# A change to a kernel

A Trainium2 kernel in raw Bass. Each change is traced through the code before it is run; then its result is given, and at the end why.

## The inputs

From the reference program:

~~~python
D_MODEL = 1024
BATCH = 1
SEQ = 512
DEPTH = 2
N_A = DEPTH // 2
N_B = DEPTH - N_A
N_HEADS = 16
HEAD_DIM = D_MODEL // N_HEADS
CONV_W = 31
FFN_DIM = 2816
FFN_CONV_W = 3
PLE_DIM = 256
Q_BLOCK = 128
LN_EPS = 1e-5
DN_ALPHA = (2.0 * DEPTH) ** 0.25
DN_BETA = (8.0 * DEPTH) ** -0.25
DEPTH_2 = 1
HEAD_DIM_2 = 64
ROPE_DIM = HEAD_DIM_2 // 4
ROPE_THETA = 500000.0
DIFF_HEADS = 4
DIFF_V_DIM = 2 * HEAD_DIM_2
NSA_HEADS = 8
NSA_KV_HEADS = 2
NSA_GROUP = NSA_HEADS // NSA_KV_HEADS
N_BRANCH = 3
CMP_BLOCK = 32
CMP_STRIDE = 16
CMP_HIDDEN = 4 * HEAD_DIM_2
SEL_BLOCK = 64
SEL_TOP_N = 16
WINDOW = 512
D_FF = 2816
SEL_Q_CHUNK = 64
MIX_WIDTH = DIFF_HEADS * DIFF_V_DIM + NSA_HEADS * HEAD_DIM_2
IN_SIZES = (DIFF_HEADS * 2 * HEAD_DIM_2, DIFF_HEADS * 2 * HEAD_DIM_2, DIFF_HEADS * DIFF_V_DIM,
            NSA_HEADS * HEAD_DIM_2) + (NSA_KV_HEADS * HEAD_DIM_2,) * 6 + (NSA_HEADS * N_BRANCH,)
IN_WIDTH = sum(IN_SIZES)
EPS = 1e-6
NEG_INF = -1e30
FORCE_SCORE = 1e9
def setup_inputs(seed=0):
    out = dict(first_inputs(seed))
    for name, value in second_inputs(seed + 1).items():
        if name != "x":
            out[name + "_2"] = value
    return out
def setup_inputs(seed=0):
    import zlib
    import numpy as np
    out = dict(_drawn_inputs(seed))
    spreads = {}
    factors = {'a_pw1_b': 4.302,
     'a_ln_g': 4.801,
     'a_ln_b': 4.452,
     'ffn_conv_b': 6.452,
     'lambda_k2_2': 40.875,
     'cmp_pe_k_2': 25.554,
     'a_pw2_b': 3.458}
    for name, (base, spread) in spreads.items():
        noise = np.random.default_rng([zlib.crc32(name.encode()), seed]).standard_normal(out[name].shape)
        drawn = base * np.exp(spread * noise) if base else spread * noise
        out[name] = jnp.asarray(drawn.astype(out[name].dtype))
    for name, factor in factors.items():
        out[name] = (out[name] * factor).astype(out[name].dtype)
    return out
~~~

## The kernel

This version passes the check below. Parts that the changes do not touch are left out, as marked.

~~~python
from contextlib import ExitStack
import concourse.bass as bass
from concourse import mybir
F32 = mybir.dt.float32
F32R = mybir.dt.float32r
BF16 = mybir.dt.bfloat16
ACT = mybir.ActivationFunctionType
ALU = mybir.AluOpType
AX_X = mybir.AxisListType.X
P = 128
S = 512
D = 1024
KT = D // P
F = 2816
FT = F // P
CONV_W = 31
# ... lines 17 to 19 left out
QT = S // P
DH = 64
# ... lines 22 to 25 left out
SLOTS = 4
LEAD = SLOTS - 1
# ... lines 28 to 34 left out
COUNTS = [("pw1", 2 * KT), ("pw2", KT)]
# ... lines 36 to 43 left out
CHUNK = {}
NCHUNKS = 0
for _n, _k in COUNTS:
    CHUNK[_n] = NCHUNKS
# ... lines 48 to 73 left out
ITEMS = [("copy", "kc", 0), ("copy", "vc", 0), ("rope", "ks", 0), ("turn", "vs", 0), ("rope", "kw", 0),
# ... lines 75 to 89 left out
BESIDE = [list(range(10 + 3 * _h, 13 + 3 * _h)) if _h < 3 else [19, 20] for _h in range(DIFF_HEADS)]
# ... lines 91 to 99 left out
ROPES = [i for i, it in enumerate(ITEMS) if it[0] == "rope"]
SECONDS = [k for k in USE if k[0] not in ("item",)]
LAMBDA_INIT = 0.2
def build_block(nc, ws, xT, pT, params, consts, rope, w1, out, stop=None):
    with ExitStack() as ctx:
        def sb(name, shape, dt=F32):
            return ctx.enter_context(nc.sbuf_tensor(name, shape, dt))
        def sem(name):
            return ctx.enter_context(nc.semaphore(name))
# ... lines 109 to 114 left out
        xf = sb("xf", [P, KT, S])
        xH = sb("xH", [P, KT, S], F32R)
        xL = sb("xL", [P, KT, S], F32R)
        tmp = sb("tmp", [P, 10, S])
        rstd = sb("rstd", [P, S])
# ... lines 120 to 122 left out
        vturn0 = sb("vturn0", [P, S])
        st = sb("st", [P, 160])
        sq = [tmp[:, 8, :], tmp[:, 9, :]]
# ... lines 126 to 137 left out
        (ropeT, ksT, kwT, vsN, vwN, gN, kcC, vcC, w1b, kcvc, blk_v, hid, hidT) = overlay(common + [
            ("w1b", [P, 2, PAIRS * CMP_HID], F32), ("kcvc", [P, 2, S], F32), ("blk_v", [P, PAIRS, 2, NC], F32),
            ("hid", [P, 2 * CMP_HID], F32), ("hidT", [P, 4, 2 * NC], F32)])
# ... lines 141 to 146 left out
        pre = flat[:, 2560:3584].rearrange("p (a b) -> p a b", a=2)
        rot = flat[:, 3584:4096]
        blk_k = flat[:, 4096:4096 + NC * CMP_BLOCK].rearrange("p (s g c) -> p s g c", s=PAIRS, g=2)
        ps = [ctx.enter_context(nc.psum_tensor(f"ps{i}", [P, 512], F32)) for i in range(8)]
        def pc(name, n=0, w=1):
            return par[:, bass.ds(PCOL[name] + n, w)]
        def cc(name, w=P):
            return con[:, CCOL[name]:CCOL[name] + w]
# ... lines 155 to 160 left out
        chunk_done = sem("chunk_done")
        bank_done = sem("bank_done")
        const_ready = sem("const_ready")
        x_high = sem("x_high")
        x_ready = sem("x_ready")
        src_ready = sem("src_ready")
        mean_ready = sem("mean_ready")
        centered = sem("centered")
        squared = sem("squared")
        sumsq = sem("sumsq")
        log_ready = sem("log_ready")
        rstd_ready = sem("rstd_ready")
        normed = sem("normed")
        affine = sem("affine")
# ... lines 175 to 185 left out
        p_high = sem("p_high")
        p_ready = sem("p_ready")
        ple_sig = sem("ple_sig")
        ple_mul = sem("ple_mul")
# ... lines 190 to 195 stand in the diff
        h_ready = sem("h_ready")
        q_free = sem("q_free")
        qkv_copied = sem("qkv_copied")
        z_ready = sem("z_ready")
# ... lines 200 to 209 left out
        updated = sem("updated")
        w1_loaded = sem("w1_loaded")
        rope_loaded = sem("rope_loaded")
        b7_read = sem("b7_read")
        second_done = sem("second_done")
        roped = sem("roped")
# ... lines 216 to 242 left out
        def fp(ap):
            return ap.bitcast(F32)
        @block.sync
        def _(sp_e):
            for c in range(2):
                sp_e.dma_start(raw[:, c, :], ws[c]).then_inc(raw_loaded[c], 16)
            for k in range(KT):
                sp_e.dma_start(xf[:, k, :], xT[k * P:k * P + P, :]).then_inc(x_loaded[k], 16)
            for c in range(2, SLOTS):
                sp_e.dma_start(raw[:, c, :], ws[c]).then_inc(raw_loaded[c], 16)
            def load(t, j):
                c = t * SLOTS + j
                sp_e.wait_ge(chunk_done, c - SLOTS + 1)
# ... lines 256 to 262 left out
            for n in range(KT):
                sp_e.wait_ge(updated, 16 + n + 1)
                sp_e.dma_start(out[n * P:n * P + P, :], xf[:, n, :]).then_inc(out_done, 16)
            sp_e.wait_ge(out_done, 16 * KT)
        @block.gpsimd
        def _(pool):
            def split(t, j):
                pool.wait_ge(high_ready, t * SLOTS + (j + 1))
                pool.tensor_tensor(wL[:, j, :], raw[:, j, :], fp(wH[:, j, :]), ALU.subtract).then_inc(low_ready, 1)
            for j in range(SLOTS):
                split(0, j)
            with pool.Fori(1, NCHUNKS // SLOTS) as t:
                for j in range(SLOTS):
                    split(t, j)
            for j in range(NCHUNKS % SLOTS):
# ... lines 278 to 283 stand in the diff
                                          "ff2_pre"])}
        XH = {n: i for i, n in enumerate(["in", "mix0", "ffn0", "mix1", "ff1_pre", "mix_pre", "mixer", "ff2_pre"])}
        NUNITS = DIFF_HEADS + NSA_HEADS
        SRC = {n: i for i, n in enumerate(["conf", "mix0", "ffn0", "mix1", "ffn1", "ff1_post", "mix_post",
                                           "ff2_post"])}
        @block.tensor
        def _(pe):
            def three(bank, w, rh, rl, start, stop, c=None):
                slot, cols = w
                pe.matmul(bank, wH[:, slot, cols], rh, start=start, stop=False)
                pe.matmul(bank, wH[:, slot, cols], rl, start=False, stop=False)
                return pe.matmul(bank, wL[:, slot, cols], rh, start=False, stop=stop)
            def tile_product(bank, c, slot, rH=xH, rL=xL):
                pe.wait_ge(low_ready, c + 1)
                for k in range(KT):
# ... lines 299 to 305 stand in the diff
                    cols = slice(k * P, k * P + P)
                    for i, b in enumerate((b0, b1)):
# ... lines 308 to 313 stand in the diff
                    pe.wait_ge(low_ready, c0 + k + 1)
                    pe.wait_ge(ready, ready_base + k + 1)
                    slot = (c0 + j) % SLOTS
                    rh = rH[:, bass.ds(k, 1), :].rearrange("p o t -> p (o t)")
# ... lines 318 to 324 left out
                    mm.then_inc(chunk_done, 1)
# ... lines 326 to 333 left out
                    one_k(k, k, last=k == nk - 1)
            def mean_product(name, src):
                i = SRC[name]
                for n in range(KT):
# ... lines 338 to 363 stand in the diff
                with pe.Fori(1, FT // 2) as t:
                    for j in range(2):
                        gate_and_up(t * 2 + j, j, t * 4 + (c0 + 2 * j))
                def banks_free(n):
                    if n == 0:
                        pe.wait_ge(h_made, 24 * inst + 24)
                full_product(f"down{inst}", FT, hH, hL, h_ready, FT * inst, banks_free)
            def ple(layer, xname):
                pe.wait_ge(p_ready, layer + 1)
                pe.wait_ge(rstd_ready, NORM[xname] + 1)
                c0 = CHUNK[f"ple{layer}"]
                first_pair(ps[0][:], ps[1][:], c0, xname)
                for i, (kind, n) in enumerate(PLE_ORDER[2:]):
# ... lines 377 to 389 left out
                    mm.then_inc(chunk_done, 1)
# ... lines 391 to 421 left out
            c0 = CHUNK["qkv"]
# ... lines 423 to 488 left out
            mean_product("mix1", xf)
            sumsq_product("mix1", 1)
            ple(1, "mix1")
# ... lines 492 to 501 stand in the diff
                pe.wait_ge(b7_read, USE["item", i])
                tile_product(ps[7][:], c0 + i, (c0 + i) % SLOTS)
            def second_step(i):
                kind = ITEMS[i][0]
                pe.wait_ge(b7_read, USE["second", i])
                if kind == "rope":
                    mm = pe.matmul(ps[7][:], cc("perm"), pre[:, ROPES.index(i) % 2, :], start=True, stop=True)
                else:
                    for t in range(QT):
                        mm = pe.transpose(ps[7][:, t * P:t * P + P], vturn0[:, t * P:t * P + P], cc("ident"))
                mm.then_inc(second_done, 1)
# ... lines 513 to 519 stand in the diff
                pe.matmul(ps[3 + i][:], cc("swap"), kcvc[:, i, :], start=True, stop=True).then_inc(swapped, 1)
            for i in range(3, 7):
                item(i)
# ... lines 523 to 611 left out
            for h in range(DIFF_HEADS):
                j = h % 2
                beside = BESIDE[h]
# ... lines 615 to 635 left out
            for j in range(4):
                for g in range(2):
# ... lines 638 to 653 left out
                    pe.wait_ge(b7_read, USE["cmp_turn", j, g])
# ... lines 655 to 667 left out
            for n in range(KT):
                for qt in range(QT):
                    mm = pe.transpose(ps[n][:, qt * P:qt * P + P], oN[:, qt, n * P:n * P + P], cc("ident"))
                mm.then_inc(o_turned, 1)
# ... lines 672 to 678 stand in the diff
        def _(act):
            def load_p(layer):
                act.dma_start(pf[:], pT[layer].rearrange("(k p) t -> p k t", p=P)).then_inc(p_loaded, 16)
# ... lines 682 to 684 left out
            def high(c, t=0):
                act.wait_ge(raw_loaded[c % SLOTS], t * 16 + 16 * (c // SLOTS + 1))
                act.activation(wH[:, c % SLOTS, :], raw[:, c % SLOTS, :], ACT.Copy).then_inc(high_ready, 1)
            def high_after(c, t=0):
                act.wait_ge(chunk_done, t * SLOTS + (c + 1))
                high(c + LEAD, t)
            def highs(name, upto=None):
                c0, n = CHUNK[name], upto or dict(COUNTS)[name]
                n = min(n, NCHUNKS - LEAD - c0)
                with act.Fori(0, n // SLOTS) as t:
                    for j in range(SLOTS):
# ... lines 696 to 706 stand in the diff
            act.activation(maskCB, cc("maskC"), ACT.Copy).then_inc(const_ready, 1)
# ... lines 708 to 725 stand in the diff
            def layer_norm(name, src, g, b):
                li = LNORM.index(name)
                if name == "mix0":
# ... lines 729 to 731 left out
                act.preload_act_table_set("natural_log_exp_and_others")
                squares(name, src, centered, 8 * li)
                inverse_std(name, 1, 0)
# ... lines 735 to 761 stand in the diff
                for i, (kind, n) in enumerate(PLE_ORDER):
                    act.wait_ge(chunk_done, c0 + i + 1)
                    if kind == "gate":
                        if n >= 4:
                            act.wait_ge(ple_free, KT * layer + n - 3)
                        act.activation(tmp[:, n % 4, :], ps[n % 4][:], ACT.Sigmoid).then_inc(ple_sig, 1)
                    high_after(c0 + i)
            def p_parts(layer):
                act.wait_ge(p_loaded, 16 * layer + 16)
                for k in range(2):
                    act.activation(pH[:, k, :], pf[:, k, :], ACT.Copy).then_inc(p_high, 1)
            def ffn(inst):
                c0 = CHUNK[f"gateup{inst}"]
                act.preload_act_table(ACT.Silu)
                with act.Fori(0, FT // 2) as t:
# ... lines 777 to 791 stand in the diff
                                       ACT.Copy).then_inc(h_high, 1)
                highs(f"down{inst}")
            act.preload_act_table(ACT.Sigmoid)
            with act.Fori(0, KT // 2) as t:
                for j in range(2):
                    act.wait_ge(conv_done, t * 2 + (j + 1))
                    for tap in range(PE_TAPS):
                        act.activation(diag[:, j, tap, :], cc("ident"), ACT.Copy,
                                       scale=pc("dw_w", t * (2 * CONV_W) + (CONV_W * j + tap))).then_inc(diag_ready, 1)
                    high_after(2 * j, t)
                    act.wait_ge(glu_banks_free, t * 2 + (j + 1))
                    act.activation(sq[j], ps[2 * j][:], ACT.Sigmoid, bias=pc("pw1_bg", t * 2 + j)).then_inc(glu_sig, 1)
# ... lines 804 to 810 left out
            def copy_qkv(p, j, which):
                act.wait_ge(chunk_done, CHUNK["qkv"] + 3 * p + which + 1)
                b = 6 if p == 0 and which == 1 else 7
                if which == 0:
                    act.activation(qT[:, j, :], ps[7][:], ACT.Copy, scale=DH ** -0.5).then_inc(qkv_copied, 1)
                elif which == 1:
                    act.activation(kT[:, j, :], ps[b][:], ACT.Copy).then_inc(qkv_copied, 1)
                else:
                    act.activation(vT[:], ps[7][:], ACT.Copy).then_inc(qkv_copied, 1)
# ... lines 820 to 822 left out
            def copy_values(p, j):
                act.wait_ge(vt_ready, p + 1)
                act.activation(vN[:, j, :, :].rearrange("p a b -> p (a b)"), ps[7][:], ACT.Copy).then_inc(qkv_copied, 1)
                act.wait_ge(qkv_copied, p * 4 + 4)
                act.sem_inc(q_free, 1)
            def softplus_log(p, h, first):
# ... lines 829 to 834 left out
                act.activation(lg[:, h, :], lg[:, h, :], ACT.Exp, scale=-1.0).then_inc(e_ready, 1)
                act.wait_ge(e_ready, p * 2 + (h + 1))
                act.activation(lg[:, h, :], lg[:, h, :], ACT.Ln, bias=1.0).then_inc(ln_ready, 1)
# ... lines 838 to 866 left out
            act.wait_ge(m_ready, KT)
            load_p(1)
            layer_norm("mix1", xf, "mix_g1", "mix_b1")
# ... lines 870 to 923 stand in the diff
            act.wait_ge(lam_steps, 2)
            act.activation(st[:, 130:132], st[:, 128:130], ACT.Exp).then_inc(lam_steps, 1)
            act.wait_ge(hid_psum, 1)
            act.activation(hid[0:2 * NC, :], ps[5][0:2 * NC, :], ACT.Gelu_apprx_tanh).then_inc(hid_ready, 1)
            item(7)
            act.wait_ge(hid_psum, 2)
            act.activation(hidT[:].rearrange("p k c -> p (k c)"), ps[3][:, 0:8 * NC], ACT.Copy).then_inc(hid_ready, 1)
            item(8)
            act.wait_ge(hid_psum, 3)
            act.activation(vcC[0:NC, :], ps[5][0:NC, 0:P], ACT.Copy).then_inc(hid_ready, 1)
            act.activation(kcC[:, 0:NC], ps[4][:, 0:NC], ACT.Copy).then_inc(hid_ready, 1)
            item(9)
            def exps(u, m):
                act.wait_ge(max_ready, 8 * u + 4 * m + 4)
                for t in range(QT):
                    qt = QT - 1 - t
                    o, f = TILE_COL[t], TILE_OFF[t]
                    act.activation(prob[:, m, f:f + TILE_W[t]], ps[3 * m + TILE_BANK[t]][:, o:o + TILE_W[t]], ACT.Exp,
                                   bias=st[:, 4 * m + qt:4 * m + qt + 1],
                                   accum_out=st[:, 8 + 4 * m + qt:9 + 4 * m + qt]).then_inc(p_exp, 1)
            def copy_turned(m, n):
                act.wait_ge(turned, n)
                for b, off, w in BANKS3:
                    act.activation(AT[:, m, off:off + w], ps[3 * m + b][:, 0:w], ACT.Copy).then_inc(at_ready, 1)
            def copy_output(u):
                act.wait_ge(o_ready, u + 1)
                if u < DIFF_HEADS:
                    act.activation(oN[:, :, u * P:u * P + P], ps[6][:].rearrange("p (q d) -> p q d", q=QT), ACT.Copy)\
                        .then_inc(o_copied, 1)
                else:
                    c = DIFF_HEADS * P + (u - DIFF_HEADS) * DH
                    act.activation(oN[:, :, c:c + DH], ps[6][:, 0:QT * DH].rearrange("p (q d) -> p q d", q=QT),
# ... lines 956 to 971 stand in the diff
            for j in range(4):
                act.wait_ge(cmp_steps, 4 * j + 3)
                act.activation(pc_n[:], pc_n[:], ACT.Exp).then_inc(cmp_exp, 1)
                for g in range(2):
# ... lines 976 to 983 left out
                    act.wait_ge(second_done, SECONDS.index(("cmp_turn", j, g)) + 1)
                    act.activation(pcT[0:NC, :, :].rearrange("p q d -> p (q d)"), ps[7][0:NC, :], ACT.Copy)\
                        .then_inc(b7_read, 1)
# ... lines 987 to 989 left out
            act.activation(st[:, 48:64], st[:, 32:48], ACT.Sqrt, scale=1.0 / P, bias=cc("eps", 2)[:, 1:2])\
                .then_inc(head_std, 1)
            for n in range(KT):
                act.wait_ge(o_turned, n + 1)
                act.activation(xH[:, n, :], ps[n][:], ACT.Copy, scale=pc("subln") if n < DIFF_HEADS else 1.0)\
# ... lines 995 to 1001 stand in the diff
        def _(dve):
            def low_part(n):
                dve.tensor_tensor(xL[:, n, :], xf[:, n, :], fp(xH[:, n, :]), ALU.subtract).then_inc(x_ready, 1)
            dve.memset(gpad[:, :, 0:CONV_W - 1], 0.0).then_inc(glu_pad, 1)
            dve.wait_ge(in_loaded, 32)
            for n in range(KT):
                dve.wait_ge(x_high, n + 1)
                low_part(n)
            dve.sem_inc(glu_banks_free, 2)
            def take_banks(name, fn):
                for n in range(KT):
                    if n < 7:
                        dve.wait_ge(bank_done, 7 * FULL[name] + n + 1)
                    else:
                        dve.wait_ge(chunk_done, CHUNK[name] + dict(COUNTS)[name])
# ... lines 1017 to 1023 stand in the diff
                        dve.scalar_tensor_tensor(dst[:, n, :], src[:, n, :], pc(g, n), rstd[:], ALU.mult,
                                                 ALU.mult).then_inc(normed, 1)
                    elif n < KT:
# ... lines 1027 to 1032 stand in the diff
                li = LNORM.index(name)
                dve.wait_ge(mean_ready, li + 1)
                for n in range(KT):
# ... lines 1036 to 1050 stand in the diff
                    i = dve.tensor_tensor(pL[:, k, :], pf[:, k, :], fp(pH[:, k, :]), ALU.subtract)
                    if k == 1:
                        i.then_inc(p_ready, 1)
            def ple_tiles(layer):
                for n in range(KT):
                    dve.wait_ge(ple_sig, KT * layer + n + 1)
                    dve.wait_ge(chunk_done, CHUNK[f"ple{layer}"] + PLE_ORDER.index(("proj", n // 4)) + 1)
                    g_n = tmp[:, n % 4, :]
                    dve.tensor_tensor(g_n, ps[4 + n % 4][:], g_n, ALU.mult).then_inc(ple_mul, 1)
                    if n == 0:
                        dve.wait_ge(affine, 16 * LNORM.index(f"mix{layer}") + 16)
                    dve.wait_ge(ple_mul, KT * layer + n + 1)
                    dve.scalar_tensor_tensor(xf[:, n, :], xf[:, n, :], ALPHA, g_n, ALU.mult, ALU.add)\
                        .then_inc(ple_free, 1)
                dve.wait_ge(ple_free, KT * layer + KT)
# ... lines 1066 to 1071 stand in the diff
                        if inst < 2:
                            dve.wait_ge(tap2, t * 2 + (FT * inst + j + 1))
                            for tap in (1, 0):
                                back = FCONV_W - 1 - tap
                                dve.scalar_tensor_tensor(tmp[:, j, back:S], ps[2 * j][:, 0:S - back],
                                                         pc(f"fcw{inst}", f * FCONV_W + tap), tmp[:, j, back:S],
# ... lines 1078 to 1083 stand in the diff
                        dve.wait_ge(h_high, t * 2 + (FT * inst + j + 1))
                        dve.tensor_tensor(hL[:, bass.ds(f, 1), :].rearrange("p o t -> p (o t)"), tmp[:, 2 + j, :],
                                          fp(hH[:, bass.ds(f, 1), :].rearrange("p o t -> p (o t)")), ALU.subtract)\
                            .then_inc(h_ready, 1)
            dve.wait_ge(glu_pad, 1)
            dve.sem_inc(conv_free, 2)
            with dve.Fori(0, KT // 2) as t:
                for j in range(2):
# ... lines 1092 to 1094 left out
                    dve.wait_ge(chunk_done, t * 4 + (2 * j + 2))
                    dve.scalar_tensor_tensor(gpad[:, j, CONV_W - 1:], ps[2 * j + 1][:], pc("pw1_ba", n), sq[j],
                                             ALU.add, ALU.mult).then_inc(glu_banks_free, 1)
                    dve.wait_ge(glu_banks_free, t * 2 + (j + 3))
                    for tap in range(PE_TAPS, CONV_W):
                        i = tap - PE_TAPS
                        w = pc("dw_w", n * CONV_W + tap)
                        dst = (conv, rstd[:])[i % 2]
# ... lines 1103 to 1114 left out
                    dve.tensor_tensor(conv, conv, rstd[:], ALU.add).then_inc(taps, 1)
# ... lines 1116 to 1121 left out
            for n in range(KT):
                dve.tensor_scalar(xf[:, n, :], xf[:, n, :], ALPHA, pc("pw2_b", n), ALU.mult, ALU.add).then_inc(res_scaled, 1)
# ... lines 1124 to 1131 left out
            dve.wait_ge(affine, 16 * LNORM.index("ffn0") + 16)
            for n in range(KT):
                dve.tensor_scalar(xf[:, n, :], xf[:, n, :], ALPHA, None, ALU.mult).then_inc(res_scaled, 1)
            def softplus(p, h):
                dve.wait_ge(ln_ready, p * 2 + (h + 1))
                for b, off, w in BANKS3:
                    dve.scalar_tensor_tensor(sp[:, h, off:off + w], ps[3 * h + b][:, 0:w], 0.0, lg[:, h, off:off + w],
                                             ALU.max, ALU.add).then_inc(sp_ready, 1)
            def pair(p):
# ... lines 1141 to 1144 left out
                dve.tensor_tensor(mL[:, m, :].rearrange("p o t -> p (o t)"), ps[6][:],
                                  fp(mH[:, m, :].rearrange("p o t -> p (o t)")), ALU.subtract).then_inc(m_ready, 1)
# ... lines 1147 to 1151 left out
            layer_norm("mix1", xf)
            ple_tiles(1)
            ffn(1)
            take_banks("down1", add_residual)
# ... lines 1156 to 1187 stand in the diff
                    blk = (blk_k, blk_v)[i]
                    for odd in range(2):
                        r = slice(DH * odd, DH * odd + DH)
                        for g in range(2):
                            src = kcvc[r, i, :] if g == odd else ps[3 + i][r, :]
                            src = src.rearrange("p (c s two) -> p s c two", s=8, two=2)
                            for half in range(2):
                                pe_ = par[r, PCOL[("pe_k", "pe_v")[i]] + 8 * half:][:, 0:8]\
                                    .unsqueeze(2).broadcast_to([DH, 8, NC])
                                ins = dve.tensor_tensor(blk[r, 8 * half:8 * half + 8, g, :],
                                                        src[:, :, half:half + NC, odd], pe_, ALU.add)
                    ins.then_inc(blocks_ready, 1)
                elif kind == "rope":
                    r = ROPES.index(i)
                    dst = {"ks": ksT[:], "kw": kwT[:], "dq": dqT[:, h % 2, :], "dk": dkT[:, h % 2, :],
                           "nq": nqT[:, h % 2, :]}[name]
                    if r == 0:
                        dve.wait_ge(rope_loaded, 16)
                    else:
                        dve.wait_ge(roped, r)
                    dve.wait_ge(second_done, SECONDS.index(("second", i)) + 1)
                    dve.tensor_tensor(rot, ps[7][:], ropeT[:, 1, :], ALU.mult).then_inc(b7_read, 1)
                    dve.tensor_tensor(pre[:, r % 2, :], pre[:, r % 2, :], ropeT[:, 0, :], ALU.mult)\
                        .then_inc(rot_ready, 1)
# ... lines 1212 to 1218 stand in the diff
                                     ALU.subtract).then_inc(lam_steps, 1)
            for i in range(7, 10):
                item(i)
            def maxima(u, m):
# ... lines 1223 to 1228 left out
            for h in range(DIFF_HEADS):
# ... lines 1230 to 1242 left out
                dve.tensor_scalar(st[:, 24:28], st[:, 20:24], st[:, 132:133], None, ALU.mult).then_inc(coef_ready, 1)
# ... lines 1244 to 1257 left out
            def compressed_maxima(j):
                dve.wait_ge(second_done, SECONDS.index(("cmp_scores", j)) + 1)
                cadd = cc("cadd", QT * NC).rearrange("p (q c) -> p q c", q=QT)
                base = 4 * j
# ... lines 1262 to 1272 left out
            def compressed_weights(j):
# ... lines 1274 to 1280 left out
                for g in range(2):
                    gate = gN[:, :, 3 * (4 * g + j)]
# ... lines 1283 to 1294 left out
            for j in range(4):
                for g in range(2):
# ... lines 1297 to 1313 left out
                    for m in range(2):
                        for t in range(QT):
                            qt = QT - 1 - t
                            f = slice(TILE_OFF[t], TILE_OFF[t] + TILE_W[t])
                            dve.tensor_scalar(prob[:, m, f], prob[:, m, f], st[:, 24 + 4 * m + qt:25 + 4 * m + qt],
                                              None, ALU.mult).then_inc(p_ready2, 1)
# ... lines 1320 to 1335 left out
            dve.tensor_reduce(st[:, 32:48], flat[:, 0:QT * DIFF_HEADS * P].rearrange("p (a d) -> p a d", d=P), AX_X,
                              ALU.add).then_inc(head_sq, 1)
# ... lines 1338 to 1345 left out
            for n in range(KT):
                dve.wait_ge(x_high, 8 * XH["mixer"] + n + 1)
                if n < DIFF_HEADS:
                    dve.scalar_tensor_tensor(xL[:, n, :], ps[n][:], pc("subln"), fp(xH[:, n, :]), ALU.mult,
                                             ALU.subtract).then_inc(x_ready, 1)
# ... lines 1351 to 1361 stand in the diff
    a = {k: np.asarray(v) for k, v in inputs.items()}
    def by_output(w):
        n = w.shape[1] // P
        return w.reshape(KT, P, n, P).transpose(2, 1, 0, 3).reshape(n, P, KT * P)
# ... lines 1366 to 1372 left out
    dq, dk, dv, nq, kc, vc, ks, vs, kw, vw, gl = [w_in[:, at[i]:at[i + 1]] for i in range(11)]
    nq = nq.reshape(D, 2, 4, DH).transpose(0, 2, 1, 3).reshape(D, 512)
# ... lines 1375 to 1440 left out
    for base in (0, DH):
# ... lines 1442 to 1461 left out
~~~

## The check

Each version is built for the chip and then run in the instruction-level simulator with its race detector on. The run must end, and the outputs must be finite and agree with the reference within bounds. A version can fail by a data race, a semaphore race, a deadlock, NaN or inf, wrong values, a read of memory that it has not written, or a refusal by the build. The simulator fills memory that was never written with NaN and refuses most reads of bytes that still belong to an earlier tile. The race detector takes semaphore waits and drains, with what follows from them, as order. Queue order serves between TensorE's matmuls and transposes, except in the row-tile case below; on another engine it does not order a compute instruction's write after an earlier compute instruction's read, whatever the distance. It also counts as data races, when nothing orders them, two engines on one PSUM bank and 32-partition quadrant, reads included; two matmuls from different row tiles of one tiling mode into one bank and quadrant; and two Pool instructions in which different Q7 cores both read or both write the same 16 partitions, the cores being counted from each operand's start partition. A wait on an engine's compute instruction covers its earlier compute instructions. Most reads of SBUF or PSUM bytes last written under another tensor's name are refused, padding included.

## Change 1, to the kernel above

~~~diff
--- before.py
+++ after.py
@@ -190,6 +190,7 @@
         ple_free = sem("ple_free")
         tap2 = sem("tap2")
         tap10 = sem("tap10")
+        gate_scaled = sem("gate_scaled")
         gate_act = sem("gate_act")
         h_made = sem("h_made")
         h_high = sem("h_high")
@@ -278,6 +279,7 @@
                 split(NCHUNKS // SLOTS, j)
         NORM = {n: i for i, n in enumerate(["conf", "mix0", "ffn0", "mix1", "ffn1", "ff1_pre", "ff1_post",
                                             "mix_pre", "mix_post", "ff2_pre", "ff2_post"])}
+        DIVIDING = {n: len([m for m in list(NORM)[:i] if not m.endswith("pre")]) for n, i in NORM.items()}
         LNORM = ["conf", "mix0", "ffn0", "mix1", "ffn1"]
         FULL = {n: i for i, n in enumerate(["pw2", "down0", "wo", "down1", "down2", "wout", "down3"])}
         XV = {n: i for i, n in enumerate(["in", "mix0", "ffn0", "mix1", "ff1_pre", "mix_pre", "mixer",
@@ -299,7 +301,7 @@
                     mm = three(bank, (slot, slice(k * P, k * P + P)), rH[:, k, :], rL[:, k, :],
                                k == 0, k == KT - 1)
                 mm.then_inc(chunk_done, 1)
-            def first_pair(b0, b1, c, xname):
+            def first_pair(b0, b1, c, xname, norm=None):
                 pe.wait_ge(low_ready, c + 2)
                 for k in range(KT):
                     pe.wait_ge(x_ready, 8 * XV[xname] + k + 1)
@@ -308,6 +310,8 @@
                         mm = three(b, ((c + i) % SLOTS, cols), xH[:, k, :], xL[:, k, :], k == 0, k == KT - 1)
                         if k == KT - 1:
                             mm.then_inc(chunk_done, 1)
+                    if norm:
+                        one_square(norm, k, 5)
             def full_product(name, nk, rH, rL, ready, ready_base, banks_free):
                 c0 = CHUNK[name]
                 def one_k(k, j, first=False, last=False):
@@ -338,26 +342,24 @@
                     pe.wait_ge(src_ready, 8 * i + n + 1)
                     mm = pe.matmul(ps[0][:], cc("mean"), src[:, n, :], start=n == 0, stop=n == KT - 1)
                 mm.then_inc(mean_ready, 1)
+            def one_square(name, n, bank):
+                pe.wait_ge(squared, 8 * NORM[name] + n + 1)
+                pe.matmul(ps[bank][:], cc("mean"), sq[n % 2], start=n == 0, stop=n == KT - 1).then_inc(sumsq, 1)
             def sumsq_product(name, bank):
-                i = NORM[name]
                 if name.endswith("post"):
                     pe.wait_ge(src_ready, 8 * SRC[name] + 2)
                 for n in range(KT):
-                    pe.wait_ge(squared, 8 * i + n + 1)
-                    pe.matmul(ps[bank][:], cc("mean"), sq[n % 2], start=n == 0, stop=n == KT - 1)\
-                        .then_inc(sumsq, 1)
-            def x_wait(name):
-                pe.wait_ge(x_ready, 8 * XV[name] + 8)
+                    one_square(name, n, bank)
             def ffn(inst, xname, ple_tiles=0):
                 c0 = CHUNK[f"gateup{inst}"]
                 def gate_and_up(f, j, c):
                     pe.wait_ge(h_made, f + (24 * inst + 1))
                     tile_product(ps[2 * j][:], c, (c0 + 2 * j) % SLOTS)
                     tile_product(ps[2 * j + 1][:], c + 1, (c0 + 2 * j + 1) % SLOTS)
-                pe.wait_ge(h_made, 24 * inst + 1)
                 if ple_tiles:
+                    pe.wait_ge(h_made, 24 * inst + 1)
                     pe.wait_ge(ple_sig, ple_tiles - 2)
-                first_pair(ps[0][:], ps[1][:], c0, xname)
+                first_pair(ps[0][:], ps[1][:], c0, xname, xname if inst >= 2 else None)
                 if ple_tiles:
                     pe.wait_ge(ple_sig, ple_tiles)
                 gate_and_up(1, 1, c0 + 2)
@@ -492,10 +494,8 @@
             ffn(1, "mix1", 2 * KT)
             mean_product("ffn1", xf)
             sumsq_product("ffn1", 1)
-            sumsq_product("ff1_pre", 2)
             ffn(2, "ff1_pre")
             sumsq_product("ff1_post", 1)
-            sumsq_product("mix_pre", 2)
             c0 = CHUNK["hybrid"]
             q_of = {"dq": dqT, "nq": nqT}
             def project_item(i):
@@ -513,7 +513,7 @@
             def item(i):
                 project_item(i)
                 second_step(i)
-            first_pair(ps[7][:], ps[6][:], c0, "mix_pre")
+            first_pair(ps[7][:], ps[6][:], c0, "mix_pre", "mix_pre")
             item(2)
             for i in range(2):
                 pe.wait_ge(b7_read, USE["item", i] + 1)
@@ -672,7 +672,6 @@
             full_product("wout", KT, xH, xL, x_ready, 8 * XV["mixer"],
                          lambda n: pe.wait_ge(x_ready, 8 * XV["mixer"] + n + 1))
             sumsq_product("mix_post", 1)
-            sumsq_product("ff2_pre", 2)
             ffn(3, "ff2_pre")
             sumsq_product("ff2_post", 1)
         @block.scalar
@@ -696,11 +695,13 @@
                         high_after(c0 + j, t)
                 for j in range(n // SLOTS * SLOTS, n):
                     high_after(c0 + j)
-            for c in range(LEAD):
+            for c in range(2):
                 high(c)
             for n in range(KT):
                 act.wait_ge(x_loaded[n], 16)
                 act.activation(xH[:, n, :], xf[:, n, :], ACT.Copy).then_inc(x_high, 1)
+            for c in range(2, LEAD):
+                high(c)
             act.wait_ge(in_loaded, 32)
             act.activation(identB, cc("ident"), ACT.Copy).then_inc(const_ready, 1)
             act.activation(maskSB, cc("maskS"), ACT.Copy).then_inc(const_ready, 1)
@@ -708,18 +709,23 @@
             for n, f in (("ff1_post", 0.5), ("ff2_post", 0.5), ("subln", 1.0 - LAMBDA_INIT)):
                 w = dict(PARAMS)[n]
                 act.activation(pc(n, 0, w), pc(n, 0, w), ACT.Copy, scale=f).then_inc(const_ready, 1)
-            def squares(name, src, ready, base, step=1):
+            def one_square(name, n, src):
                 i = NORM[name]
+                if 8 * i + n - 1 > 0:
+                    act.wait_ge(sumsq, 8 * i + n - 1)
+                act.activation(sq[n % 2], src[:, n, :], ACT.Square).then_inc(squared, 1)
+            def squares(name, src, ready, base):
                 for n in range(KT):
-                    act.wait_ge(ready, base + step * (n + 1))
-                    if 8 * i + n - 1 > 0:
-                        act.wait_ge(sumsq, 8 * i + n - 1)
-                    act.activation(sq[n % 2], src[:, n, :], ACT.Square).then_inc(squared, 1)
+                    act.wait_ge(ready, base + (n + 1))
+                    one_square(name, n, src)
+            def square_and_high(name, n):
+                one_square(name, n, xf)
+                act.activation(xH[:, n, :], xf[:, n, :], ACT.Copy, scale=pc(name, n)).then_inc(x_high, 1)
             def inverse_std(name, bank, eps):
                 i = NORM[name]
                 act.wait_ge(sumsq, 8 * i + 8)
-                if i:
-                    act.wait_ge(normed, 8 * i)
+                if DIVIDING[name]:
+                    act.wait_ge(normed, 8 * DIVIDING[name])
                 act.activation(rstd[:], ps[bank][:], ACT.Ln, bias=cc("eps", 2)[:, eps:eps + 1]).then_inc(log_ready, 1)
                 act.wait_ge(log_ready, i + 1)
                 act.activation(rstd[:], rstd[:], ACT.Exp, scale=-0.5).then_inc(rstd_ready, 1)
@@ -735,27 +741,30 @@
                 if name == "conf":
                     act.preload_act_table(ACT.Silu)
                 for n in range(KT + 2):
-                    if name[:4] == "conf" or name == "ffn1":
-                        if n >= KT:
-                            continue
-                    else:
+                    if name == "ffn1":
                         if n < KT:
-                            act.wait_ge(normed, 8 * NORM[name] + n + 1)
+                            act.wait_ge(normed, 8 * DIVIDING[name] + n + 1)
+                            act.activation(src[:, n, :], src[:, n, :], ACT.Identity, bias=pc(b, n))\
+                                .then_inc(affine, 2)
+                        if 1 <= n <= KT:
+                            act.wait_ge(affine, 16 * li + 2 * n)
+                            square_and_high("ff1_pre", n - 1)
+                        continue
+                    if name != "conf":
+                        if n < KT:
+                            act.wait_ge(normed, 8 * DIVIDING[name] + n + 1)
                             act.activation(xH[:, n, :], src[:, n, :], ACT.Identity, bias=pc(b, n)).then_inc(x_high, 1)
                         if n >= 2:
                             act.wait_ge(x_ready, 8 * XV[name] + n - 1)
                             act.activation(src[:, n - 2, :], src[:, n - 2, :], ACT.Identity, bias=pc(b, n - 2))\
                                 .then_inc(affine, 2)
                         continue
-                    act.wait_ge(normed, 8 * NORM[name] + n + 1)
-                    if name == "conf":
+                    if n < KT:
+                        act.wait_ge(normed, n + 1)
                         act.activation(src[:, n, :], src[:, n, :], ACT.Silu, scale=pc(g, n), bias=pc(b, n))\
                             .then_inc(affine, 1)
                         act.wait_ge(affine, 2 * n + 1)
                         act.activation(cH[:, n, :], src[:, n, :], ACT.Copy).then_inc(affine, 1)
-                    elif name == "ffn1":
-                        act.activation(src[:, n, :], src[:, n, :], ACT.Identity, scale=pc(g, n), bias=pc(b, n))\
-                            .then_inc(affine, 2)
             def ple(layer):
                 c0 = CHUNK[f"ple{layer}"]
                 act.preload_act_table(ACT.Sigmoid)
@@ -777,15 +786,16 @@
                     for j in range(2):
                         f = t * 2 + j
                         high_after(c0 + 2 * j, t)
-                        act.wait_ge(h_made, t * 2 + (24 * inst + j + 1))
                         if inst < 2:
+                            act.wait_ge(h_made, t * 2 + (24 * inst + j + 1))
                             act.activation(tmp[:, j, :], ps[2 * j][:], ACT.Identity,
                                            scale=pc(f"fcw{inst}", f * FCONV_W + 2), bias=pc(f"fcb{inst}", f))\
                                 .then_inc(tap2, 1)
                             act.wait_ge(tap10, t * 4 + (2 * FT * inst + 2 * j + 2))
                             act.activation(tmp[:, j, :], tmp[:, j, :], ACT.Silu).then_inc(gate_act, 1)
                         else:
-                            act.activation(tmp[:, j, :], ps[2 * j][:], ACT.Silu).then_inc(gate_act, 1)
+                            act.wait_ge(gate_scaled, t * 2 + (FT * (inst - 2) + j + 1))
+                            act.activation(tmp[:, j, :], tmp[:, j, :], ACT.Silu).then_inc(gate_act, 1)
                         high_after(c0 + 2 * j + 1, t)
                         act.wait_ge(h_made, t * 2 + (24 * inst + 2 + j + 1))
                         act.activation(hH[:, bass.ds(f, 1), :].rearrange("p o t -> p (o t)"), tmp[:, 2 + j, :],
@@ -870,54 +880,37 @@
             ple(1)
             ffn(1)
             layer_norm("ffn1", xf, "ffn_g1", "ffn_b1")
-            def pre_norm(name, ready, base, step=1):
-                act.preload_act_table_set("natural_log_exp_and_others")
-                squares(name, xf, ready, base, step)
-                inverse_std(name, 2, 1)
+            def pre_norm(name, base):
                 for n in range(KT):
-                    act.wait_ge(normed, 8 * NORM[name] + n + 1)
-                    act.activation(xH[:, n, :], tmp[:, n, :], ACT.Copy, scale=pc(name, n)).then_inc(x_high, 1)
+                    act.wait_ge(updated, base + n + 1)
+                    square_and_high(name, n)
+                inverse_std(name, 5, 1)
             def post_norm(name):
                 act.preload_act_table_set("natural_log_exp_and_others")
                 squares(name, tmp, src_ready, 8 * SRC[name])
                 inverse_std(name, 1, 1)
-            pre_norm("ff1_pre", affine, 64, 2)
+            inverse_std("ff1_pre", 5, 1)
             ffn(2)
             act.wait_ge(chunk_done, CHUNK["down2"] + FT)
             act.dma_start(ropeT[:].rearrange("p a t -> p (a t)"), rope).then_inc(rope_loaded, 16)
             for kv in range(2):
                 act.dma_start(w1b[:, kv, :], w1[kv]).then_inc(w1_loaded, 16)
             post_norm("ff1_post")
-            pre_norm("mix_pre", updated, 0)
+            pre_norm("mix_pre", 0)
             c0 = CHUNK["hybrid"]
-            def take_item(i):
-                kind, name, h = ITEMS[i]
-                act.wait_ge(chunk_done, c0 + i + 1)
-                if kind == "copy":
-                    act.activation(kcvc[:, i, :], ps[7 - i][:], ACT.Copy).then_inc(b7_read, 1)
-                elif kind == "rope":
-                    r = ROPES.index(i)
-                    if r >= 2:
-                        act.wait_ge(roped, r - 1)
-                    act.activation(pre[:, r % 2, :], ps[7][:], ACT.Copy,
-                                   scale=DH ** -0.5 if name in ("dq", "nq") else 1.0).then_inc(b7_read, 1)
-                else:
-                    act.activation(vturn0[:], ps[7][:], ACT.Sigmoid if kind == "gate" else ACT.Copy)\
-                        .then_inc(b7_read, 1)
-                high_after(c0 + i)
             def take_second(i):
                 kind, name, h = ITEMS[i]
                 if kind in ("turn", "gate"):
                     act.wait_ge(second_done, SECONDS.index(("second", i)) + 1)
                     if kind == "gate":
-                        act.activation(gN[:], ps[7][:].rearrange("p (q g) -> p q g", q=QT)[:, :, 0:24], ACT.Copy)\
+                        act.activation(gN[:], ps[7][:].rearrange("p (q g) -> p q g", q=QT)[:, :, 0:24], ACT.Sigmoid)\
                             .then_inc(b7_read, 1)
                     else:
                         dst = {"vs": vsN[:], "vw": vwN[:], "dv": dvN[:, h % 2, :, :]}[name]
                         act.activation(dst, ps[7][:].rearrange("p (q g) -> p q g", q=QT), ACT.Copy)\
                             .then_inc(b7_read, 1)
             def item(i):
-                take_item(i)
+                high_after(c0 + i)
                 take_second(i)
             for i in range(7):
                 item(i)
@@ -956,16 +949,16 @@
                                    ACT.Copy).then_inc(o_copied, 1)
             for h in range(DIFF_HEADS):
                 beside = BESIDE[h]
-                take_item(beside[0])
+                high_after(c0 + beside[0])
                 if h:
                     act.wait_ge(turned, h)
                 exps(h, 0)
                 exps(h, 1)
-                take_item(beside[1])
+                high_after(c0 + beside[1])
                 if h:
                     copy_output(h - 1)
                 for i in beside[2:]:
-                    take_item(i)
+                    high_after(c0 + i)
                 copy_turned(0, h + 1)
                 for i in beside[2:]:
                     take_second(i)
@@ -995,7 +988,7 @@
                     .then_inc(x_high, 1)
             highs("wout")
             post_norm("mix_post")
-            pre_norm("ff2_pre", updated, 8)
+            pre_norm("ff2_pre", 8)
             ffn(3)
             post_norm("ff2_post")
         @block.vector
@@ -1017,7 +1010,7 @@
                     fn(n)
             def add_residual(n):
                 dve.tensor_tensor(xf[:, n, :], ps[n][:], xf[:, n, :], ALU.add).then_inc(src_ready, 1)
-            def normalise(name, dst, src, finish, lag=1, g=None):
+            def normalise(name, dst, src, finish, lag, g=None):
                 dve.wait_ge(rstd_ready, NORM[name] + 1)
                 for n in range(KT + lag):
                     if n < KT and g:
@@ -1027,6 +1020,10 @@
                         dve.tensor_tensor(dst[:, n, :], src[:, n, :], rstd[:], ALU.mult).then_inc(normed, 1)
                     if n >= lag:
                         finish(n - lag)
+            def pre_low(name, n):
+                dve.wait_ge(x_high, 8 * XH[name] + n + 1)
+                dve.scalar_tensor_tensor(xL[:, n, :], xf[:, n, :], pc(name, n), fp(xH[:, n, :]), ALU.mult,
+                                         ALU.subtract).then_inc(x_ready, 1)
             def layer_norm(name, src, g=None, b=None):
                 if name != "conf":
                     g, b = f"{name[:3]}_g{name[3]}", f"{name[:3]}_b{name[3]}"
@@ -1036,15 +1033,15 @@
                     dve.tensor_tensor(src[:, n, :], src[:, n, :], ps[0][:], ALU.subtract).then_inc(centered, 1)
                 def finish(n):
                     if name == "ffn1":
-                        return
-                    if name == "conf":
+                        pre_low("ff1_pre", n)
+                    elif name == "conf":
                         dve.wait_ge(affine, 2 * n + 2)
                         dve.tensor_tensor(cL[:, n, :], src[:, n, :], fp(cH[:, n, :]), ALU.subtract).then_inc(c_ready, 1)
                     else:
                         dve.wait_ge(x_high, 8 * XH[name] + n + 1)
                         dve.scalar_tensor_tensor(xL[:, n, :], src[:, n, :], pc(b, n), fp(xH[:, n, :]), ALU.add,
                                                  ALU.subtract).then_inc(x_ready, 1)
-                normalise(name, src, src, finish, 2, g if name not in ("conf", "ffn1") else None)
+                normalise(name, src, src, finish, 3 if name == "ffn1" else 2, g)
             def ple(layer):
                 for k in range(2):
                     dve.wait_ge(p_high, 2 * layer + k + 1)
@@ -1066,6 +1063,8 @@
             def ffn(inst):
                 c0 = CHUNK[f"gateup{inst}"]
                 dve.sem_inc(h_made, 2)
+                if inst >= 2:
+                    dve.wait_ge(rstd_ready, NORM[("ff1_pre", "ff2_pre")[inst - 2]] + 1)
                 with dve.Fori(0, FT // 2) as t:
                     for j in range(2):
                         f = t * 2 + j
@@ -1078,6 +1077,10 @@
                                                          ALU.mult, ALU.add).then_inc(tap10, 1)
                                 if tap == 1:
                                     dve.wait_ge(tap10, t * 4 + (2 * FT * inst + 2 * j + 1))
+                        else:
+                            dve.wait_ge(chunk_done, t * 4 + (c0 + 2 * j + 1))
+                            dve.wait_ge(h_made, t * 2 + (24 * inst + j + 1))
+                            dve.tensor_tensor(tmp[:, j, :], ps[2 * j][:], rstd[:], ALU.mult).then_inc(gate_scaled, 1)
                         dve.wait_ge(gate_act, t * 2 + (FT * inst + j + 1))
                         dve.wait_ge(chunk_done, t * 4 + (c0 + 2 * j + 2))
                         dve.tensor_tensor(tmp[:, 2 + j, :], ps[2 * j + 1][:], tmp[:, j, :], ALU.mult).then_inc(h_made, 1)
@@ -1156,32 +1159,44 @@
             layer_norm("ffn1", xf)
             def copy_product(n):
                 dve.tensor_copy(tmp[:, n, :], ps[n][:]).then_inc(src_ready, 1)
-            def pre_norm(name):
-                def finish(n):
-                    dve.wait_ge(x_high, 8 * XH[name] + n + 1)
-                    dve.scalar_tensor_tensor(xL[:, n, :], tmp[:, n, :], pc(name, n), fp(xH[:, n, :]), ALU.mult,
-                                             ALU.subtract).then_inc(x_ready, 1)
-                normalise(name, tmp, xf, finish, 2)
-            def post_norm(name):
-                def finish(n):
-                    dve.wait_ge(normed, 8 * NORM[name] + n + 1)
-                    dve.scalar_tensor_tensor(xf[:, n, :], tmp[:, n, :], pc(name, n), xf[:, n, :], ALU.mult, ALU.add)\
-                        .then_inc(updated, 1)
-                normalise(name, tmp, tmp, finish, 1)
-            dve.wait_ge(affine, 80)
-            pre_norm("ff1_pre")
+            def scale_product(n):
+                dve.tensor_tensor(tmp[:, n, :], ps[n][:], rstd[:], ALU.mult).then_inc(src_ready, 1)
+            def post_norm(name, following=None):
+                dve.wait_ge(rstd_ready, NORM[name] + 1)
+                for n in range(KT + 3):
+                    if n < KT:
+                        dve.tensor_tensor(tmp[:, n, :], tmp[:, n, :], rstd[:], ALU.mult).then_inc(normed, 1)
+                    if 1 <= n <= KT:
+                        dve.wait_ge(normed, 8 * DIVIDING[name] + n)
+                        dve.scalar_tensor_tensor(xf[:, n - 1, :], tmp[:, n - 1, :], pc(name, n - 1), xf[:, n - 1, :],
+                                                 ALU.mult, ALU.add).then_inc(updated, 1)
+                    if n >= 3 and following:
+                        pre_low(following, n - 3)
             ffn(2)
-            take_banks("down2", copy_product)
-            post_norm("ff1_post")
-            dve.wait_ge(updated, 8)
-            pre_norm("mix_pre")
+            take_banks("down2", scale_product)
+            post_norm("ff1_post", "mix_pre")
+            dve.wait_ge(rstd_ready, NORM["mix_pre"] + 1)
             lam = pc("lams", 0, 4 * DH).rearrange("p (a b d) -> p a b d", a=2, b=2)
             dve.tensor_tensor(st[:, 0:2 * DH].rearrange("p (a d) -> p a d", a=2), lam[:, :, 0, :], lam[:, :, 1, :],
                               ALU.mult).then_inc(lam_steps, 1)
             dve.wait_ge(lam_steps, 1)
             dve.tensor_reduce(st[:, 128:130], st[:, 0:2 * DH].rearrange("p (a d) -> p a d", a=2), AX_X, ALU.add)\
                 .then_inc(lam_steps, 1)
-            def item(i):
+            hybrid0 = CHUNK["hybrid"]
+            def take_item(i):
+                kind, name, h = ITEMS[i]
+                dve.wait_ge(chunk_done, hybrid0 + i + 1)
+                if kind == "copy":
+                    dve.tensor_tensor(kcvc[:, i, :], ps[7 - i][:], rstd[:], ALU.mult).then_inc(b7_read, 1)
+                elif kind == "rope":
+                    r = ROPES.index(i)
+                    if r >= 2:
+                        dve.wait_ge(roped, r - 1)
+                    dve.scalar_tensor_tensor(pre[:, r % 2, :], ps[7][:], DH ** -0.5 if name in ("dq", "nq") else 1.0,
+                                             rstd[:], ALU.mult, ALU.mult).then_inc(b7_read, 1)
+                else:
+                    dve.tensor_tensor(vturn0[:], ps[7][:], rstd[:], ALU.mult).then_inc(b7_read, 1)
+            def finish_item(i):
                 kind, name, h = ITEMS[i]
                 if kind == "copy":
                     dve.wait_ge(swapped, i + 1)
@@ -1212,7 +1227,15 @@
                     dve.wait_ge(rot_ready, r + 1)
                     dve.wait_ge(b7_read, USE["second", i] + 1)
                     dve.tensor_tensor(dst, pre[:, r % 2, :], rot, ALU.add).then_inc(roped, 1)
-            for i in (2, 0, 1, 3, 4, 5, 6):
+            def item(i):
+                take_item(i)
+                finish_item(i)
+            take_item(0)
+            take_item(1)
+            item(2)
+            finish_item(0)
+            finish_item(1)
+            for i in range(3, 7):
                 item(i)
             dve.wait_ge(lam_steps, 3)
             dve.scalar_tensor_tensor(st[:, 132:133], st[:, 131:132], -LAMBDA_INIT, st[:, 130:131], ALU.add,
@@ -1351,11 +1374,9 @@
                 else:
                     dve.tensor_tensor(xL[:, n, :], ps[n][:], fp(xH[:, n, :]), ALU.subtract).then_inc(x_ready, 1)
             take_banks("wout", copy_product)
-            post_norm("mix_post")
-            dve.wait_ge(updated, 16)
-            pre_norm("ff2_pre")
+            post_norm("mix_post", "ff2_pre")
             ffn(3)
-            take_banks("down3", copy_product)
+            take_banks("down3", scale_product)
             post_norm("ff2_post")
 def lay_out(inputs):
     import numpy as np
~~~

### Trace

1. Inventory, in diff order.
 - New semaphore `gate_scaled`; new table `DIVIDING`.
 - PE: `first_pair` gains `norm`, interleaving `one_square` into bank 5. `ffn` drops its `h_made` wait for inst 2 and 3. Separate pre-norm sums (bank 2) and `x_wait` go.
 - ACT: `high(2)` moves behind the xH copies; `square_and_high` writes sq and xH from unnormalised xf. `inverse_std` waits on `DIVIDING`, `layer_norm("ffn1")` is merged with ff1_pre, and silu reads tmp after `gate_scaled`. `take_item` is removed, and the gate sigmoid moves behind the transpose.
 - DVE: `pre_low`, gate scaling, `scale_product`, fused `post_norm`, `take_item` into kcvc, pre and vturn0, new item order.

2. Algebra. Is a factor of rstd lost? xH+xL = xf·g, and rstd is one value per token, equal on all partitions. Gate: `ps[2 * j]*rstd`, then silu. Up stays unscaled, so h lacks one rstd, and `scale_product` multiplies down2 and down3 by it. wout keeps `copy_product`, because hybrid items are scaled in `take_item`. The gate item is scaled, transposed, then given `ACT.Sigmoid`; a transpose commutes with an elementwise function. ffn1's g moves to DVE `normalise(..., g)` and ACT adds only the bias. Values agree.

3. `DIVIDING`: conf..ffn1 give 0..4; ff1_pre 5, ff1_post 5, mix_pre 6, mix_post 6, ff2_pre 7, ff2_post 7. `normed` rises only in the five layer norms and three post norms. `inverse_std("ff1_pre")` waits 40, mix_pre 48, ff2_pre 56: each is the total reached by the previous rstd reader. ff1_post also waits only 40, yet gate scaling and `scale_product` read rstd later. Its squares wait `src_ready` up to n=7, raised by `scale_product(7)`, which covers those reads. For mix_post the same wait on `copy_product` covers DVE's `take_item` reads.

4. Does the ffn1/ff1_pre interleave lock? DVE lag is 3: iteration 3 raises normed 4, then `pre_low(0)`. ACT n=1 writes affine 1, then square and xH 0. n=2: square 1 waits sumsq 40, already met. n=3: after normed 4, square 2 waits sumsq 41, needing PE `one_square(0)`, which follows x_ready 1, from `pre_low(0)`, which needs x_high 1: done at n=1. Middle, n=5: square 4 waits sumsq 43, from `pre_low(2)` at DVE iteration 5, needing x_high 3 from ACT n=3. At n=8, square 7 waits sumsq 46, needing `pre_low(5)` at DVE iteration 8 and x_high 6 from ACT n=6. Runs through. sq[n%2] is overwritten only after the sum of n-2. The affine wait 64+2n covers tile n-1.

5. Weights for `first_pair`: it waits low_ready c+2, and ACT's preceding `highs` ends at chunk c+2 through LEAD=3. ACT need not leave the norm to supply them. At startup high(0), high(1), x, high(2) keep chunk order, and Pool waits on counts.

6. Fused `post_norm`. Iteration n updates tile n-1; `pre_low(m)` comes at iteration m+3. ACT square m needs updated m+1 and the sum of m-2, which needs `pre_low(m-2)`, already issued. m=0 needs updated 1; m=7 needs updated 8 and the sum of 5, from `pre_low(5)` at iteration 8, before `pre_low(7)` at 10. Update reads tmp behind `normed`; ACT reads xf behind `updated`; DVE reads xH behind `x_high`. The final call has no `following`.

7. Banks. Can bank 5 collide? Its former reader is DVE's bank take; squared (ACT, behind DVE) orders the first new sum. ACT reads bank 5 after all 8 sums. The next PE writer is down2/down3, behind `h_made`, itself behind DVE's `rstd_ready` wait; in hybrid the next visible use is the hid product, whose blocks DVE makes after `rstd_ready`. Banks 0/1, or 7/6, are opened after x_ready, which DVE raises after taking the banks and after rstd_ready. That replaces the dropped `h_made` wait. Groups in banks 0, 1 and 5 are separate zero regions; the Trainium skill's PSUM page says first_mm clears only its own bank and quadrants.

8. FFN loop, inst 2. f=0: DVE waits chunk_done c0+1 and h_made 49 (the sem_inc gave 50), writes tmp[0], gate_scaled 1. ACT waits 1, silu in place, gate_act 45; DVE waits FT·2+1=45. f=2: h_made 51 means h0 is complete, so tmp[0] is free. Last f=21 (t=10, j=1): gate_scaled 22; inst 3 starts at 23 with FT·1+1=23. PE refills bank 2j for f+2 only at h_made 24·inst+f+3, after h_f, hence after the scaling read. tmp[2+j] reuse is still covered: ACT waited h_made of f-1, which follows hL of f-2 in DVE, and DVE waited that h_high.

9. Operand rules: every new DVE product has one PSUM input and SBUF rstd, with fp32 output in SBUF. The Trainium skill's PSUM page allows at most one tensor input from PSUM. Legal.

10. Items 0 to 6. `take_item(0)` reads bank 7 after hybrid0+1 and `take_item(1)` bank 6; PE refills bank 7 behind b7_read. The swaps wait kcvc's increments; `finish_item` reads kcvc after `swapped`. Item 2: DVE writes pre[0], PE waits b7_read and permutes, DVE waits second_done before rot and the in-place multiply. r>=2 waits roped r-1, meaning r-2 has finished. vturn0 is now written by DVE: are the older transposes finished? For items 3 and 5, chunk_done of the new item is a later PE instruction, so it covers them. Order 0, 1, 2, finish 0, finish 1 matches PE's item(2) before the swaps. b7_read increments stay serial through PE.

11. Items 7 to 9: DVE waits lam_steps 3, which ACT gives after items 0 to 6; ACT's `take_second` needs only PE, fed by DVE's completed takes. ACT's hid waits need blocks already made in `finish_item`. No cycle on the printed lines.

12. Items beside the heads. ACT formerly took them before and after the head's two `exps`; now DVE's `item` must. DVE's head-loop calls and PE's order there are in omitted lines, so whether every turn item is taken, and before anything PE needs later, cannot be established. The same holds for rstd as scratch in that stretch and for leftover calls to the removed helpers. No fault follows from printed lines.

13. Weighing: norms, counts, bank ownership and algebra close. The riskiest new access on printed lines is the read of rstd by `scale_product` against ACT's next Ln into rstd, closed by the `src_ready` wait in `squares`. The remaining exposure is a stall in the head loop, from DVE now having two roles there. Forecast: it passes.

Verdict before the run: it passes the check (chance of passing: 70 in 100).

### Result

The version passed the check.

## Why change 1 passed

A near version deadlocked:

~~~text
DeadlockException: Deadlock detected!
simulate(): machine quiescent with 16 timeline(s) still parked — deadlock:
  core 0 I-10667: parked on SemWait { wait: SyncWait { sync_type: semaphore, id: 115, ant_name: Some("chunk_done"), wait_mode: sem_ge_reg, wait_value: None, wait_reg: Some("SP_tmp_71") }, receive_overhead_ns: 0 }
  core 0 I-164: parked on SemWait { wait: SyncWait { sync_type: semaphore, id: 113, ant_name: Some("high_ready"), wait_mode: sem_ge_reg, wait_value: None, wait_reg: Some("Pool_tmp_161") }, receive_overhead_ns: 35 }
[cut]
~~~

From that version to this one:

~~~diff
--- before.py
+++ after.py
@@ -357,6 +357,6 @@
                     tile_product(ps[2 * j][:], c, (c0 + 2 * j) % SLOTS)
                     tile_product(ps[2 * j + 1][:], c + 1, (c0 + 2 * j + 1) % SLOTS)
-                pe.wait_ge(h_made, 24 * inst + 1)
                 if ple_tiles:
+                    pe.wait_ge(h_made, 24 * inst + 1)
                     pe.wait_ge(ple_sig, ple_tiles - 2)
                 first_pair(ps[0][:], ps[1][:], c0, xname, xname if inst >= 2 else None)
~~~

The change puts the ff1_pre and ff2_pre square sums inside `first_pair`, which closes a ring of three engines. In `square_and_high`, ACT must see sumsq `8 * i + n - 1` before square n. PE gives a sum only in `one_square(norm, k, 5)`, after x_ready for tile k. DVE raises that x_ready in `pre_low`, called from `layer_norm("ffn1")`, before it enters `ffn(2)`.

The ring turns only if PE can enter `first_pair` before DVE reaches `dve.sem_inc(h_made, 2)`. Keeping `pe.wait_ge(h_made, 24 * inst + 1)` inside `if ple_tiles:` allows this.

In the near version PE waits for 49 at inst 2, while h_made stands at 48. ACT does squares 0 and 1, then square 2 waits for sumsq 41. `pre_low` of tile 2 waits for a third x_high, so DVE never reaches the sem_inc.

The message fits. SP on `chunk_done` and Pool on `high_ready` are the starved ends. The PE, ACT and DVE waits are not in the printed part, so inst 2 is the likely place, being met first in the code.

The rule comes from the code: a wait may not stand ahead of work that its own increment needs. Removing it exposes no bank: x_ready already follows DVE's reads of banks 0 and 1 and, through `rstd_ready`, ACT's read of bank 1 in `inverse_std`.

On a chip. No chip run of this version is shown, and a pass in the simulator leaves that open.

The trace in hindsight. The forecast was right. Steps 4 and 6 decided it by running the ring with correct counts, and step 7 saw that x_ready replaces the dropped wait; no step said that keeping the wait would deadlock.

Step 9 is false: "every new DVE product has one PSUM input". `pre_low` and the products in `post_norm` read none. Step 6 says `pre_low(m-2)` is "already issued"; it comes in iteration m+1, just after the update that raises `updated` m+1.

Step 10's item 5 and step 12's head loop rested on left-out lines, as did equal rstd on all partitions in step 2. The pass settles these doubts for the simulator.

To carry over. When a producer loop is moved inside a consumer that starts with a wait, check that the wait's increment is not issued by an engine that first needs that loop's results; then check what else orders the banks the wait guarded.
